# A change to a kernel

A Trainium2 kernel in raw Bass. Each change is traced through the code before it is run; then its result is given, and at the end why.

## The inputs

From the reference program:

~~~python
D_MODEL = 1024
BATCH = 1
SEQ = 256
DEPTH = 2
DEC_BATCH = 1
DEC_SEQ = 256
PAST_LEN = 128
GRID_W = 64
Q_BLOCK = 128
ROPE_THETA = 10000.0
EPS = 1e-6
N_HEADS_A = 8
N_KV_HEADS_A = 2
HEAD_DIM_A = 64
N_HEADS_B = 8
QK_NOPE_DIM = 64
QK_ROPE_DIM = 32
V_DIM_B = 64
Q_LORA = 256
KV_LORA = 128
WIDTH_A = N_HEADS_A * HEAD_DIM_A
WIDTH_B = N_HEADS_B * V_DIM_B
D_MIX = WIDTH_A + WIDTH_B
KV_WIDTH_A = N_KV_HEADS_A * HEAD_DIM_A
D_IN = WIDTH_A + 2 * KV_WIDTH_A + Q_LORA + KV_LORA + QK_ROPE_DIM
D_FF = 2816
CONV_W = 3
N_MOD = 6
kernel_name = "hybrid_gqa_mla_convffn_encoder"
_drawn_inputs = setup_inputs
def setup_inputs(seed: int = 0) -> dict:
    key = jax.random.key(seed)
    ks = jax.random.split(key, 24)
    f32 = jnp.float32
    def nrm(k, shape, scale):
        return jax.random.normal(k, shape, f32) * scale
    def gain(k, shape):
        return 1.0 + 0.02 * jax.random.normal(k, shape, f32)
    return {
        "x_prompt": nrm(ks[0], (BATCH, SEQ, D_MODEL), 1.0),
        "x_sample": nrm(ks[1], (DEC_BATCH, DEC_SEQ, D_MODEL), 1.0),
        "c_prompt": nrm(ks[2], (BATCH, D_MODEL), 1.0),
        "c_sample": nrm(ks[3], (DEC_BATCH, D_MODEL), 1.0),
        "w_ada": nrm(ks[4], (DEPTH, D_MODEL, N_MOD * D_MODEL), 0.02),
        "b_ada": nrm(ks[5], (DEPTH, N_MOD * D_MODEL), 0.01),
        "g_attn": gain(ks[6], (DEPTH, D_MODEL)),
        "w_in": nrm(ks[7], (DEPTH, D_MODEL, D_IN), D_MODEL ** -0.5),
        "g_q_a": gain(ks[8], (DEPTH, HEAD_DIM_A)),
        "g_k_a": gain(ks[9], (DEPTH, HEAD_DIM_A)),
        "g_cq": gain(ks[10], (DEPTH, Q_LORA)),
        "w_uq": nrm(ks[11], (DEPTH, Q_LORA, N_HEADS_B * (QK_NOPE_DIM + QK_ROPE_DIM)), Q_LORA ** -0.5),
        "g_ckv": gain(ks[12], (DEPTH, KV_LORA)),
        "w_ukv": nrm(ks[13], (DEPTH, KV_LORA, N_HEADS_B * (QK_NOPE_DIM + V_DIM_B)), KV_LORA ** -0.5),
        "g_out_a": gain(ks[14], (DEPTH, WIDTH_A)),
        "g_out_b": gain(ks[15], (DEPTH, WIDTH_B)),
        "w_o": nrm(ks[16], (DEPTH, D_MIX, D_MODEL), D_MIX ** -0.5),
        "g_ffn": gain(ks[17], (DEPTH, D_MODEL)),
        "w_up": nrm(ks[18], (DEPTH, D_MODEL, 2 * D_FF), D_MODEL ** -0.5),
        "conv_w": nrm(ks[19], (DEPTH, CONV_W, 2 * D_FF), CONV_W ** -0.5),
        "conv_b": nrm(ks[20], (DEPTH, 2 * D_FF), 0.01),
        "w_down": nrm(ks[21], (DEPTH, D_FF, D_MODEL), D_FF ** -0.5),
        "g_final": gain(ks[22], (D_MODEL,)),
    }
def setup_inputs(seed=0):
    import zlib
    import numpy as np
    out = dict(_drawn_inputs(seed))
    spreads = {}
    factors = {'g_attn': 8.0,
     'g_q_a': 8.0,
     'g_k_a': 8.0,
     'g_cq': 8.0,
     'g_ckv': 6.842,
     'g_out_a': 7.082,
     'g_out_b': 7.209,
     'g_ffn': 5.532,
     'conv_b': 8.0,
     'g_final': 2.821}
    for name, (base, spread) in spreads.items():
        noise = np.random.default_rng([zlib.crc32(name.encode()), seed]).standard_normal(out[name].shape)
        drawn = base * np.exp(spread * noise) if base else spread * noise
        out[name] = __import__('jax').numpy.asarray(drawn.astype(out[name].dtype))
    for name, factor in factors.items():
        out[name] = (out[name] * factor).astype(out[name].dtype)
    return out
~~~

## The kernel

This version passes the check below. Parts that the changes do not touch are left out, as marked.

~~~python
from contextlib import ExitStack
import concourse.bass as bass
import numpy as np
from concourse import mybir
F32 = mybir.dt.float32
F32R = mybir.dt.float32r
ALU = mybir.AluOpType
ACT = mybir.ActivationFunctionType
AX_X = mybir.AxisListType.X
P = 128
D_MODEL = 1024
DEPTH = 2
SEQ = 256
NSEQ = 2
T = NSEQ * SEQ
TT = T // P
KD = D_MODEL // P
# ... lines 18 to 20 left out
HEADS = 8
HD = 64
KV_HEADS = 2
NOPE = 64
ROT = 32
QK_B = NOPE + ROT
Q_LORA = 256
KV_LORA = 128
D_FF = 2816
FT = D_FF // P
N_MOD = 6
C_CQ = 0
C_CKV = C_CQ + Q_LORA
C_KR = C_CKV + KV_LORA
C_Q = C_KR + ROT
# ... lines 36 to 47 stand in the diff
S_UP, S_DOWN = [], []
_at = S_FFN
for _n in GROUPS:
    S_UP.append(_at)
    S_DOWN.append(_at + 2 * _n)
    _at += 2 * _n + KD
SLOTS = _at
# ... lines 55 to 57 left out
PC_GOUT = PC_GFFN + KD
PC_GCQ = PC_GOUT + KD
PC_GCKV = PC_GCQ + 2
PC_BADA = PC_GCKV + 1
PC_CW = PC_BADA + N_MOD * KD
PC_CB = PC_CW + 3 * 2 * FT
NPC = PC_CB + 2 * FT
SHIFT_A, SCALE_A, GATE_A, SHIFT_F, SCALE_F, GATE_F = range(N_MOD)
PAIRS = [("a", s, (p, p + 4)) for s in range(NSEQ) for p in range(4)]
PAIRS += [("b", s, (h, h + 1)) for s in range(NSEQ) for h in range(0, HEADS, 2)]
NP = len(PAIRS)
VW = HD + 1
S_BANK, PT_BANK, QT_BANK, O_BANK = (0, 2), 4, 6, 7
# ... lines 71 to 77 stand in the diff
ADA_RING = 4
HALVED = (4, 5, 6, 7, 8, 10)
# ... lines 80 to 88 stand in the diff
        plan += [(("up", g, i), S_UP[g] + 2 * i, n) for i, n in enumerate(ups[g])]
        plan += [(("down", g, m), S_DOWN[g] + m, n) for m, n in enumerate(downs[g])]
    plan = [((0,) + key, at, n) for key, at, n in plan]
    plan += [((1, "unit", i), SLOTS + S_WO - 1, 1) for i in range(1, KD + 1)]
# ... lines 93 to 96 left out
ADA_SLOT_AT = [0] * KD + [at for _, at, n in ADA_PLAN for _ in range(n)]
# ... lines 98 to 100 left out
def behind(k):
    at = ADA_SLOT_AT[k - ADA_RING]
# ... lines 103 to 112 left out
def plan_banks(L, count):
    use = {}
    def take(key, bank):
        use[key] = (bank, count[bank])
# ... lines 117 to 130 stand in the diff
    take("kat", 7)
    for k in range(KD):
        take(("ot", k), k % 4)
    for m in range(KD):
# ... lines 135 to 146 left out
def encoder_kernel(nc, x_t, c_t, c_rows, w_slots, shift_slots, ada_slots, params, g_qk, g_fin, tables, ident_d, y_t):
    ctx = ExitStack()
    with ctx:
# ... lines 150 to 152 left out
        def put(name, shape, dt=F32, at=None):
            size = 4 * int(np.prod(shape[1:]))
            if at is None:
                at = base[0]
                base[0] += (size + 31) // 32 * 32
            return nc.alloc_sbuf_tensor_at(name, shape, dt, offset=at)
        x = put("x", [P, KD, T])
        at_h = base[0]
        h_hi = put("h_hi", [P, KD, T], F32R)
        h_lo = put("h_lo", [P, KD, T], F32R)
# ... lines 163 to 166 left out
        w_hi = put("w_hi", [P, RING, SLOT], F32R)
        w_lo = put("w_lo", [P, RING, SLOT], F32R)
# ... lines 169 to 171 left out
        at_proj = base[0]
        proj = put("proj", [P, TT, D_IN])
        at_o = base[0]
# ... lines 175 to 180 left out
        par = put("par", [P, DEPTH, NPC])
# ... lines 182 to 184 left out
        ident = put("ident", [P, P])
        ones = put("ones", [P, P])
        eps = put("eps", [P, 1])
# ... lines 188 to 190 left out
        cg = put("cg", [P, 2, 2, HD])
        sg_t = put("sg_t", [P, 2, 2, HD])
        st_lat = put("st_lat", [P, 2, 8])
        st_qk = put("st_qk", [P, 2, 40])
# ... lines 195 to 197 left out
        va = put("va", [P, TT, KV_HEADS, VW])
        part = put("part", [P, 2, KD, NSEQ])
        unread = put("unread", [P, 6 * DEPTH])
        assert base[0] <= nc.sbuf_usable_end, base[0]
        qb = put("qb", [P, TT, HEADS, QK_B], at=at_h)
# ... lines 203 to 206 left out
        ct_hi = put("ct_hi", [P, 3, T], F32R, at=at_att)
        ct_lo = put("ct_lo", [P, 3, T], F32R, at=at_att + 6144)
# ... lines 209 to 211 left out
        ka_t = put("ka_t", [P, T], at=at_att + 24576)
        qb_tmp = put("qb_tmp", [P, TT, HEADS, ROT], at=at_att + 26624)
        junk_o = put("junk_o", [P, 512], at=at_cg)
        shift_row = put("shift_row", [NSEQ, SLOT], at=at_o)
# ... lines 216 to 224 stand in the diff
        ps = ctx.enter_context(nc.psum_tensor("ps", [P, 8, 512], F32))
        def qk_stat(r, h0, nh):
            return st_qk[:, r, :].rearrange("p (t h) -> p t h", t=TT)[:, :, h0:h0 + nh]
        cos_a = tab[:, 0, 0:2 * HD].rearrange("p (e d) -> p e d", e=2)
# ... lines 229 to 235 left out
        raw_landed = [sem(f"raw_landed{j}") for j in range(RING)]
# ... lines 237 to 245 left out
        full = [sem(f"bank_full{b}") for b in range(8)]
        free = [sem(f"bank_free{b}") for b in range(8)]
# ... lines 248 to 253 left out
        h_ready = sem("h_ready")
        sq_q = sem("sq_q")
        lat_sq = sem("lat_sq")
        lat_ready = sem("lat_ready")
        ct_hi_ready = sem("ct_hi_ready")
        ct_ready = sem("ct_ready")
        qk_sq = sem("qk_sq")
        qk_ms = sem("qk_ms")
        qk_root = sem("qk_root")
# ... lines 263 to 269 left out
        va_ready = sem("va_ready")
# ... lines 271 to 290 left out
        def bank(key):
            return USE[0][key][0]
        def n_use(L, key):
            return USE[L][key][1]
        def wait_full(eng, L, key, plus=0):
            eng.wait_ge(full[bank(key)], n_use(L, key) + 1 + plus)
        def wait_free(eng, L, key, plus=0):
            n = n_use(L, key) + plus
            if type(n) is not int or n > 0:
                eng.wait_ge(free[bank(key)], n)
# ... lines 301 to 305 left out
        def _(sp):
# ... lines 307 to 339 left out
        def _(pool):
# ... lines 341 to 360 left out
            for L in range(DEPTH):
# ... lines 362 to 379 left out
                pool.sem_inc(b_ready, 1)
                lo_slots(L * SLOTS + S_WO + 3, L * SLOTS + SLOTS)
        @block.tensor
        def _(pe):
            mm = nc.tensor.matmul
            pe.sem_inc(slot_free, RING - 1)
            def slot(L, s):
                pe.wait_ge(split_done, L * SLOTS + s + 1)
                return (L * SLOTS + s) % RING
            def product(out, stat, mov, first, last, release=0):
                hh = mm(out, stat[0], mov[0], start=first, stop=False)
                hl = mm(out, stat[0], mov[1], start=False, stop=False)
                if release >= 1:
                    hh.then_inc(slot_free, 1)
                if release >= 2:
                    hl.then_inc(slot_free, 1)
                return mm(out, stat[1], mov[0], start=False, stop=last)
# ... lines 397 to 399 left out
            def norm_sums(L, half):
# ... lines 401 to 405 left out
                if used > 0:
                    pe.wait_ge(free[6], used)
                for t in range(TT):
                    last = mm(ps[:, 6, t:t + 1], ssum[:, t * P:t * P + P], ones[:, 0:1], start=True, stop=True)
                last.then_inc(full[6], 1)
                pe.wait_ge(free[6], used + 1)
                pe.wait_ge(rstd_ready, n + 1)
                for t in range(TT):
                    last = mm(ps[:, 6, t * P:t * P + P], rstd[:, t:t + 1].broadcast_to([P, P]), ident[:], start=True, stop=True)
                last.then_inc(full[6], 1)
# ... lines 416 to 421 stand in the diff
                for t in range(TT):
                    last = nc.tensor.transpose(ps[:, k % 4, t * P:t * P + P], o_sb[:, t, k * P:k * P + P], ident[:])
                last.then_inc(full[k % 4], 1)
            def out_tile(L, m, ks, release):
                j = slot(L, S_WO + m)
                if 0 in ks:
                    wait_free(pe, L, ("wo", m))
# ... lines 429 to 432 left out
                if KD - 1 in ks:
                    last.then_inc(full[4 + m % 2], 1)
            def down_tile(L, g, m, ks, release):
# ... lines 436 to 445 left out
                if n - 1 in ks:
                    last.then_inc(full[bank(key)], 1)
            pe.wait_ge(const_ready, 1)
            pe.wait_ge(c_ready, 1)
            for k in range(KD):
                if k % 4 == 0:
                    pe.wait_ge(shift0_landed[k // 4], 16)
                for b in range(2):
                    last = mm(ps[0:NSEQ, b, :], cact[:, k, :], shift0[:, k, b * 512:(b + 1) * 512], start=(k == 0),
                              stop=(k == KD - 1))
                    if k == KD - 1:
                        last.then_inc(full[b], 1)
            pe.wait_ge(loaded, 16 * N_LOADS)
            pe.wait_ge(row_ready, 1)
            for j in range(KD):
                last = nc.tensor.transpose(ps[:, 7, 2 * j:2 * j + 2], shift_row[:, j * P:(j + 1) * P],
                                           ident[0:NSEQ, 0:NSEQ])
# ... lines 463 to 501 stand in the diff
                    if s == 0:
                        pe.wait_ge(ct_ready, 3 * L + 2)
# ... lines 504 to 513 stand in the diff
                    for t in range(TT):
                        key = ("ukv", s, t)
                        wait_free(pe, L, key)
                        product(ps[:, bank(key), :], [r[:, 2, t * P:t * P + P] for r in (ct_hi, ct_lo)],
                                [r[:, j, s * 512:s * 512 + 512] for r in (w_hi, w_lo)], True, True,
                                int(s == 0 and t == 0)).then_inc(full[bank(key)], 1)
                wait_free(pe, L, "kat")
                pe.wait_ge(qk_ready, len(QK_BLOCKS) * (L + 1))
                for t in range(TT):
                    last = nc.tensor.transpose(ps[:, 7, t * P:t * P + P], proj[:, t, C_K:C_K + P], ident[:])
                last.then_inc(full[7], 1)
                def fill(j, part):
# ... lines 526 to 531 stand in the diff
                        if group == "a":
                            last = nc.tensor.transpose(ps[:, QT_BANK, q * P:q * P + P],
                                                       proj[:, 2 * s + q, C_Q + heads[0] * P:C_Q + heads[0] * P + P],
                                                       ident[:])
# ... lines 536 to 539 left out
                                                       kb[:, 2 * s + q, heads[part], :], ident[:])
                    last.then_inc(qt_full, 1)
                def scores(j):
                    group, s, heads = PAIRS[j]
# ... lines 544 to 553 stand in the diff
                        for q in range(2):
                            if group == "a":
                                st, mv = qk_t[:, j % 2, u, 0, q * P:q * P + P], ka_t[:, s * SEQ:(s + 1) * SEQ]
                            else:
                                st, mv = qk_t[0:QK_B, j % 2, u, 0, q * P:q * P + P], qk_t[0:QK_B, j % 2, u, 1, :]
                            last = mm(ps[:, S_BANK[j % 2] + u, q * SEQ:(q + 1) * SEQ], st, mv, start=True, stop=True)
                    last.then_inc(s_full, 1)
                def prob_transposes(j):
                    if j == 0:
                        for t in range(2, TT):
                            key = ("ukv", 1, t)
                            pe.wait_ge(free[bank(key)], n_use(L, key) + 1)
                    pe.wait_ge(pt_ready, NP * L + j)
                    for u in range(2):
                        for q in range(2):
                            pe.wait_ge(exp_ready, 4 * (NP * L + j) + 2 * u + q + 1)
                            for k in range(2):
                                last = nc.tensor.transpose(ps[:, PT_BANK + u, k * SEQ + q * P:k * SEQ + q * P + P],
                                                           prob[:, j % 2, 2 * u + q, k * P:k * P + P], ident[:])
                    last.then_inc(pt_full, 1)
# ... lines 574 to 580 stand in the diff
                        for q in range(2):
                            for k in range(2):
                                v = va[:, 2 * s + k, u, :] if group == "a" else vb[:, 2 * s + k, heads[u], :]
                                c = (2 * u + q) * VW
# ... lines 585 to 614 left out
                for g, n in enumerate(GROUPS):
                    peeled = 0
                    if g == 0:
                        peeled = 1
                        for k in range(KD):
                            pe.wait_ge(h_ready, 16 * L + 8 + k + 1)
# ... lines 621 to 659 left out
        def _(act):
            A = nc.scalar.activation
# ... lines 662 to 672 left out
            def make_h(L, half):
                sh, sc = (SHIFT_A, SCALE_A) if half == 0 else (SHIFT_F, SCALE_F)
                act.wait_ge(mod_ready, max(ADA_NUMBER[(L, sc)], ADA_NUMBER.get((L, sh), 0)) + 2)
                for k in range(KD):
                    n = 16 * L + 8 * half + k
                    act.wait_ge(xn_ready, n + 1)
                    if n >= 2:
                        act.wait_ge(h_ready, n - 1)
                    for s in range(NSEQ):
                        c = slice(s * SEQ, (s + 1) * SEQ)
                        A(hf[:, k % 2, c], xn[:, k % 2, c], ACT.Identity, bias=mod[:, L, sh, k, s:s + 1],
                          scale=mod[:, L, sc, k, s:s + 1])
                    nc.scalar.drain()
                    nc.scalar.copy(h_hi[:, k, :], hf[:, k % 2, :]).then_inc(h_hi_ready, 1)
            def square_x(k, n):
                A(sq_x[:, n % 2, :], x[:, k, :], ACT.Square).then_inc(sq_ready, 1)
            def hi_slot(j, n, landed):
                act.wait_ge(slot_free, n + 1)
                act.wait_ge(raw_landed[j], landed)
                nc.scalar.copy(w_hi[:, j, :], w_raw[:, j, :]).then_inc(hi_done, 1)
            def split_hi(L, s):
                n = L * SLOTS + s
                if n < DEPTH * SLOTS:
                    hi_slot(n % RING, n, 16 * (n // RING + 1))
            def stats(g, s):
                for t in (2 * s, 2 * s + 1):
                    A(junk_o[:], o_sb[:, t, 512 * g:512 * g + 512], ACT.Square, scale=512 ** -0.5,
                      accum_out=st_o[:, 0, 2 * t + g:2 * t + g + 1])
                    nc.scalar.drain()
            def group_root(g):
                A(st_o[:, 1, g::2], st_o[:, 0, g::2], ACT.Sqrt, bias=eps[:]).then_inc(o_root, 1)
            def output_hi(L, k):
                wait_full(act, L, ("ot", k))
                A(h_hi[:, k, :], ps[:, k % 4, :], ACT.Identity,
                  scale=par[:, L, PC_GOUT + k:PC_GOUT + k + 1]).then_inc(ot_hi_ready, 1)
            act.wait_ge(c_landed, 32)
            A(cact[:], cact[:], ACT.Silu).then_inc(c_ready, 1)
            A(c_all[:], c_all[:], ACT.Silu).then_inc(c_rows_ready, 1)
# ... lines 711 to 716 left out
            for b in range(2):
                act.wait_ge(full[b], 1)
                nc.scalar.copy(shift_row[:, b * 512:(b + 1) * 512], ps[0:NSEQ, b, :])
            nc.scalar.drain()
            act.sem_inc(row_ready, 1)
            for b in range(2):
                act.sem_inc(free[b], 1)
            for s in range(3):
                split_hi(0, s)
# ... lines 726 to 778 stand in the diff
                    for t in tiles:
                        key = ("ukv", s, t)
                        wait_full(act, L, key)
                        to = kb[:, t, :, 0:NOPE] if s == 0 else vb[:, t, :, 0:HD]
                        nc.scalar.copy(to, ps[:, bank(key), :].rearrange("p (h d) -> p h d", h=HEADS)
                                       ).then_inc(free[bank(key)], 1)
# ... lines 785 to 788 left out
                act.sem_inc(free[7], 1)
                act.sem_inc(ka_ready, 1)
                def take_fill(j, part):
                    act.wait_ge(qt_full, FILLS * L + fills_before(j) + part + 1)
# ... lines 793 to 800 left out
                    act.sem_inc(qt_ready, 1)
                for i in range(-1, NP + 1):
# ... lines 803 to 821 left out
                    if 0 <= i < NP:
                        act.wait_ge(max_ready, NP * L + i + 1)
                        for c in range(4):
                            A(prob[:, i % 2, c, :], ps[:, S_BANK[i % 2] + c // 2, (c % 2) * SEQ:(c % 2 + 1) * SEQ],
                              ACT.Exp, bias=nmx[:, i, c:c + 1]).then_inc(exp_ready, 1)
# ... lines 827 to 854 left out
                for g, n in enumerate(GROUPS):
                    first = sum(GROUPS[:g])
                    with act.Fori(0, n // 2) as it:
                        for e in range(2):
                            tile = L * FT + first + e
                            for half in range(2):
# ... lines 861 to 863 left out
                                A(u_sb[:, e, half, :], ps[:, bank(key), :], ACT.Identity,
                                  bias=par[:, L, bass.ds(ft + PC_CB, 1)],
                                  scale=par[:, L, bass.ds(ft + (PC_CW + 2 * FT), 1)]).then_inc(mid_tap, 1)
# ... lines 867 to 890 left out
        def _(dve):
            V = nc.vector
            taken = [KD]
            def ada_at(L, key):
                for _ in range(ADA_TAKES.get((L,) + key, 0)):
                    (ada_half_slot if taken[0] // KD in HALVED else ada_slot)(taken[0] // KD, taken[0] % KD)
                    taken[0] += 1
# ... lines 898 to 915 left out
            def ada_half_slot(n, q):
# ... lines 917 to 921 left out
                for t in range(2):
                    for s in range(NSEQ):
                        V.scalar_tensor_tensor(out=ada_prod[:, 512 * s:512 * s + 512],
                                               in0=ada_raw[:, q % 4, 512 * t:512 * t + 512], scalar=1.0,
                                               in1=ps[:, 6 + s, :], op0=ALU.mult, op1=ALU.mult,
                                               accum_out=part[:, half, 2 * (q % 4) + t, s:s + 1])
# ... lines 928 to 933 left out
            def finish(L, v, total):
                m = mod[:, L, v, :, :]
                bias = par[:, L, PC_BADA + v * KD:PC_BADA + (v + 1) * KD]
# ... lines 937 to 979 left out
            def output_lo(L, k):
# ... lines 981 to 985 left out
                dve.sem_inc(free[k % 4], 1)
                dve.sem_inc(ot_ready, 1)
            def add_square(n):
# ... lines 989 to 991 left out
                dve.sem_inc(sq_q, 1)
            def update_x(L, key, k, v, plus=0, done=True):
# ... lines 994 to 1003 left out
                dve.sem_inc(free[bank(key)], 1)
                if done:
                    dve.sem_inc(x_upd, 1)
            dve.sem_inc(ada_used, 4)
# ... lines 1008 to 1014 left out
            dve.sem_inc(ssum_ready, 1)
            dve.wait_ge(full[7], 1)
            finish(0, SHIFT_A, ps[:, 7, 0:2 * KD].rearrange("p (k s) -> p k s", s=2))
            dve.sem_inc(free[7], 1)
            for L in range(DEPTH):
# ... lines 1020 to 1022 left out
                for w in range(2):
                    g = gqk[:, L, w:w + 1, :]
                    V.tensor_tensor(cg[:, w], cos_a, g.broadcast_to([P, 2, HD]), ALU.mult)
                    for hf_ in range(2):
                        def quarter(ap, f):
                            return ap.rearrange("p e (s f d) -> p e s f d", s=2, f=2)[:, :, :, f, :]
                        V.tensor_tensor(quarter(sg_t[:, w], hf_), quarter(sin_a, hf_),
                                        quarter(g, 1 - hf_).broadcast_to([P, 2, 2, HD // 4]), ALU.mult)
                ada_at(L, ("in", 0))
                dve.wait_ge(lat_sq, L + 1)
# ... lines 1033 to 1044 stand in the diff
                                        rot_view(sin_b[:, e:e + 1, :], f).broadcast_to([P, 2, 2, ROT // 4]), ALU.mult)
                for e in range(2):
# ... lines 1047 to 1094 stand in the diff
                        dve.wait_ge(s_full, NP * L + i + 1)
                        V.tensor_reduce(out=nmx[:, i, :], in_=ps[:, b:b + 2, :].rearrange("p u (q k) -> p (u q) k", q=2),
                                        op=ALU.max, axis=AX_X, negate=True).then_inc(max_ready, 1)
                    if 0 <= i - 2 < NP:
# ... lines 1099 to 1105 left out
                        for u in range(2):
                            col = heads[u] * HD + (512 if group == "b" else 0)
# ... lines 1108 to 1110 left out
                        dve.sem_inc(o_done, 1)
# ... lines 1112 to 1131 left out
                dve.sem_inc(ssum_ready, 1)
                normalise(L, 1)
                c_half[0] = None
                for g, n in enumerate(GROUPS):
                    first = sum(GROUPS[:g])
                    def tile(i, quad):
                        e = i % 2
                        at = 4 * quad + (first + i)
# ... lines 1140 to 1174 left out
                dve.sem_inc(ssum_ready, 1)
            assert taken[0] == N_ADA, taken
            root_inverse(2 * DEPTH)
            dve.wait_ge(full[6], USES[6] + 2)
            for k in range(KD):
                V.scalar_tensor_tensor(out=x[:, k, :], in0=x[:, k, :], scalar=gfin[:, k:k + 1], in1=ps[:, 6, :],
                                       op0=ALU.mult, op1=ALU.mult).then_inc(y_done, 1)
# ... lines 1182 to 1196 left out
def _pack(inp):
# ... lines 1198 to 1211 left out
    slots = np.zeros((DEPTH, SLOTS, P, SLOT), np.float32)
    w_in = f["w_in"]
    wa, kva = HEADS * HD, KV_HEADS * HD
    order = []
    base_cq = wa + 2 * kva
    order += list(range(base_cq, base_cq + Q_LORA + KV_LORA + ROT))
    for p in range(4):
        for g in range(2):
# ... lines 1220 to 1228 stand in the diff
    v = f["w_ukv"].reshape(DEPTH, P, HEADS, 2, HD).transpose(0, 1, 3, 2, 4)
    slots[:, S_UKV] = v.reshape(DEPTH, P, SLOT)
    def by_column_tile(w, k):
        n = w.shape[2] // P
# ... lines 1233 to 1235 left out
    first = 0
# ... lines 1237 to 1243 left out
    par = [_columns(f["g_attn"], KD), _columns(f["g_ffn"], KD),
# ... lines 1245 to 1266 left out
~~~

## The check

Each version is built for the chip and then run in the instruction-level simulator with its race detector on. The run must end, and the outputs must be finite and agree with the reference within bounds. A version can fail by a data race, a semaphore race, a deadlock, NaN or inf, wrong values, a read of memory that it has not written, or a refusal by the build. The simulator fills memory that was never written with NaN and refuses most reads of bytes that still belong to an earlier tile.

## Change 1, to the kernel above

~~~diff
--- before.py
+++ after.py
@@ -36,12 +36,14 @@
 C_K = C_Q + HEADS * HD
 C_V = C_K + KV_HEADS * HD
 D_IN = C_V + KV_HEADS * HD
-CHUNKS = [(C_CQ, 256), (C_CKV, 160), (C_Q, 256), (C_Q + 256, 256), (C_K, 256)]
+CHUNKS = [(C_CQ, Q_LORA + KV_LORA + ROT, 2), (C_Q, HEADS * HD, 2), (C_K, 2 * KV_HEADS * HD, 4)]
+S_CHUNK = [0, KD // 2, KD]
+LAT_BANK = (2, 3, 2)
 SLOT = 1024
 RING = 4
 GROUPS = [8, 8, 6]
 S_IN = 0
-S_UQ = S_IN + 2 * len(CHUNKS)
+S_UQ = S_IN + 10
 S_UKV = S_UQ + 2
 S_WO = S_UKV + 1
 S_FFN = S_WO + KD
@@ -71,7 +73,7 @@
 def fills_before(j):
     return sum(1 if PAIRS[i][0] == "a" else 2 for i in range(j))
 FILLS = fills_before(NP)
-QK_BLOCKS = [(0, 0, 4), (0, 4, 4), (1, 8, 2)]
+QK_BLOCKS = [(0, 0, 8), (1, 8, 2)]
 ORDER = [(0, SCALE_A), (0, GATE_A), (0, SHIFT_F), (0, SCALE_F), (0, GATE_F),
          (1, SHIFT_A), (1, SCALE_A), (1, GATE_A), (1, SCALE_F), (1, SHIFT_F), (1, GATE_F)]
 ADA_NUMBER = {v: n for n, v in enumerate(ORDER)}
@@ -80,9 +82,9 @@
 def ada_half(n, q):
     return (n + q // 4) % 2
 def ada_plan():
-    plan = [(("in", 0), 4, 1), (("in", 1), 8, 1), (("in", 2), 9, 1)]
+    plan = [(("in", 0), 2, 4)]
     plan += [(("unit", i), S_WO - 1, 1) for i in range(1, NP + 1)]
-    plan += [(("wo", m), S_WO + m, 1) for m in range(1, 6)]
+    plan += [(("wo", m), S_WO + m, 1) for m in range(1, 5)]
     ups = [[1] * 8, [1, 2, 1, 2, 1, 2, 1, 1], [2, 1, 1, 1, 1, 1]]
     downs = [[0, 1, 1, 1, 1, 1, 1, 1], [0, 1, 1, 1, 1, 1, 1, 1], [0] * 8]
     for g in range(len(GROUPS)):
@@ -117,14 +119,17 @@
         count[bank] += 1
     take("norm1", 6)
     take("rstd1", 6)
-    for c in range(len(CHUNKS)):
-        for t in range(TT):
-            take(("proj", c, t), t)
+    for t in range(TT):
+        take(("proj", 0, t), t)
+    for t in range(TT):
+        take(("proj", 1, t), 4 + t)
+    for b in range(2):
+        take(("kv", b), b)
     for j in range(3):
-        take(("lat", j), 4 + j)
+        take(("lat", j), LAT_BANK[j])
     for s in range(2):
         for t in range(TT):
-            take(("uq", s, t), t)
+            take(("uq", s, t), 4 + t)
     for s in range(2):
         for t in range(TT):
             take(("ukv", s, t), 4 + t % 2)
@@ -216,9 +221,10 @@
         xn = put("xn", [P, 2, T], at=at_o)
         hf = put("hf", [P, 2, T], at=at_o + 4096)
         sq_x = put("sq_x", [P, 2, T], at=at_o + 10240)
-        sq_qk = put("sq_qk", [P, TT, 4 * HD], at=at_o)
-        rope_tmp = put("rope_tmp", [P, TT, 4 * HD], at=at_o + 4096)
         junk = put("junk", [P, 512], at=at_o + 14336)
+        sq_qk = put("sq_qk", [P, TT, HEADS * HD], at=at_o)
+        rope_tmp = put("rope_tmp", [P, TT, HEADS * HD], at=at_o + 8192)
+        sq_k = put("sq_k", [P, TT, P], at=at_proj)
         u_sb = put("u_sb", [P, 2, 2, T], at=at_proj)
         sil = put("sil", [P, 2, T], at=at_proj + 8192)
         af = put("af", [P, 2, T], at=at_proj + 12288)
@@ -416,6 +422,11 @@
                 if next_key:
                     wait_free(pe, L, next_key)
                     keep_warm(bank(next_key), NORM_WARM)
+            def latent_transposes(L, i):
+                wait_free(pe, L, ("lat", i))
+                for t in range(TT):
+                    last = nc.tensor.transpose(ps[:, LAT_BANK[i], t * P:t * P + P], proj[:, t, i * P:i * P + P], ident[:])
+                last.then_inc(full[LAT_BANK[i]], 1)
             def output_transposes(L, k):
                 pe.wait_ge(o_ready, 2 * L + k // 4 + 1)
                 wait_free(pe, L, ("ot", k))
@@ -463,39 +474,40 @@
             last.then_inc(full[7], 1)
             for L in range(DEPTH):
                 norm_sums(L, 0)
-                for c, (col, width) in enumerate(CHUNKS):
-                    if c == len(CHUNKS) - 1:
+                def part(c, j, k, t, out, first, last, release=0):
+                    _, width, n = CHUNKS[c]
+                    w = [r[:, j, k % n * width:(k % n + 1) * width] for r in (w_hi, w_lo)]
+                    return product(out, [r[:, k, t * P:t * P + P] for r in (h_hi, h_lo)], w, first, last, release)
+                for c in range(2):
+                    for k in range(KD):
+                        if k % 2 == 0:
+                            j = slot(L, S_IN + S_CHUNK[c] + k // 2)
+                        if c == 0:
+                            pe.wait_ge(h_ready, 16 * L + k + 1)
+                        for t in range(TT):
+                            key = ("proj", c, t)
+                            if k == 0:
+                                wait_free(pe, L, key)
+                            last = part(c, j, k, t, ps[:, bank(key), 0:CHUNKS[c][1]], k == 0, k == KD - 1,
+                                        int(k % 2 == 0 and t == 0))
+                            if k == KD - 1:
+                                last.then_inc(full[bank(key)], 1)
+                for t in range(TT):
+                    if t % 2 == 0:
+                        wait_free(pe, L, ("kv", t // 2))
+                    for k in range(KD):
+                        if t == 0 and k % 4 == 0:
+                            slot(L, S_IN + S_CHUNK[2] + k // 4)
+                        j = (L * SLOTS + S_IN + S_CHUNK[2] + k // 4) % RING
+                        last = part(2, j, k, t, ps[:, t // 2, t % 2 * 256:t % 2 * 256 + 256], k == 0, k == KD - 1,
+                                    int(k == 0 and t == 0))
+                    if t % 2 == 1:
+                        last.then_inc(full[t // 2], 1)
+                    if t == 1:
                         pe.wait_ge(lat_ready, L + 1)
-                        for j in range(3):
-                            wait_free(pe, L, ("lat", j))
-                            for t in range(TT):
-                                last = nc.tensor.transpose(ps[:, 4 + j, t * P:t * P + P], proj[:, t, j * P:j * P + P], ident[:])
-                            last.then_inc(full[4 + j], 1)
-                    halves = [0, 0]
-                    def part(k, t, first, last, release=0):
-                        j = halves[k // 4]
-                        w = [r[:, j, (k % 4) * width:(k % 4 + 1) * width] for r in (w_hi, w_lo)]
-                        st = [r[:, k, t * P:t * P + P] for r in (h_hi, h_lo)]
-                        return product(ps[:, t, 0:width], st, w, first, last, release)
-                    if c == 0:
-                        for k in range(KD):
-                            if k % 4 == 0:
-                                halves[k // 4] = slot(L, S_IN + k // 4)
-                            pe.wait_ge(h_ready, 16 * L + k + 1)
-                            for t in range(TT):
-                                if k == 0:
-                                    wait_free(pe, L, ("proj", c, t))
-                                last = part(k, t, k == 0, k == KD - 1, int(k == 0 and t == 0))
-                                if k == KD - 1:
-                                    last.then_inc(full[t], 1)
-                    else:
-                        for t in range(TT):
-                            wait_free(pe, L, ("proj", c, t))
-                            for k in range(KD):
-                                if t == 0 and k % 4 == 0:
-                                    halves[k // 4] = slot(L, S_IN + 2 * c + k // 4)
-                                last = part(k, t, k == 0, k == KD - 1, 2 * int(k == 0 and t == 0))
-                            last.then_inc(full[t], 1)
+                        for i in range(2):
+                            latent_transposes(L, i)
+                latent_transposes(L, 2)
                 width = 4 * QK_B
                 for s in range(2):
                     j = slot(L, S_UQ + s)
@@ -504,10 +516,10 @@
                     for t in range(TT):
                         wait_free(pe, L, ("uq", s, t))
                         for k in range(2):
-                            last = product(ps[:, t, 0:width], [r[:, k, t * P:t * P + P] for r in (ct_hi, ct_lo)],
+                            last = product(ps[:, 4 + t, 0:width], [r[:, k, t * P:t * P + P] for r in (ct_hi, ct_lo)],
                                            [r[:, j, k * width:(k + 1) * width] for r in (w_hi, w_lo)], k == 0, k == 1,
                                            (1 + int(s == 0)) * int(k == 0 and t == 0))
-                        last.then_inc(full[t], 1)
+                        last.then_inc(full[4 + t], 1)
                 def expand_kv(s):
                     j = slot(L, S_UKV)
                     pe.wait_ge(ct_ready, 3 * L + 3)
@@ -526,6 +538,9 @@
                     group, s, heads = PAIRS[j]
                     n = FILLS * L + fills_before(j) + part
                     pe.wait_ge(qt_ready, n)
+                    if j == 0:
+                        key = ("uq", 1, QT_BANK - 4)
+                        pe.wait_ge(free[QT_BANK], n_use(L, key) + 1)
                     if group == "b" and j == NP // 2 and part == 0:
                         pe.wait_ge(b_ready, L + 1)
                     for q in range(2):
@@ -544,10 +559,11 @@
                     pe.wait_ge(qt_ready, FILLS * L + fills_before(j + 1))
                     if j == 0:
                         pe.wait_ge(ka_ready, L + 1)
-                    if j < 2:
-                        for t in range(S_BANK[j], S_BANK[j] + 2):
-                            key = ("uq", 1, t)
-                            pe.wait_ge(free[bank(key)], n_use(L, key) + 1)
+                    if j == 0:
+                        for b in range(2):
+                            pe.wait_ge(free[b], n_use(L, ("kv", b)) + 1)
+                    elif j == 1:
+                        pe.wait_ge(ct_ready, 3 * L + 3)
                     else:
                         pe.wait_ge(exp_ready, 4 * (NP * L + j - 1))
                     for u in range(2):
@@ -574,7 +590,7 @@
                 def outputs(j):
                     group, s, heads = PAIRS[j]
                     if j == 0:
-                        pe.wait_ge(va_ready, L + 1)
+                        pe.wait_ge(va_ready, 2 * L + 2)
                     pe.wait_ge(o_done, NP * L + j)
                     pe.wait_ge(pt_ready, NP * L + j + 1)
                     for u in range(2):
@@ -726,53 +742,49 @@
             for L in range(DEPTH):
                 root_of_norm(n_use(L, "norm1") + 1, 2 * L)
                 make_h(L, 0)
-                split_hi(L, 3)
-                for c, (col, width) in enumerate(CHUNKS):
-                    for t in range(TT):
-                        wait_full(act, L, ("proj", c, t))
-                        if col == C_K:
-                            nc.scalar.copy(proj[:, t, C_K:C_V], ps[:, t, 0:P])
-                            nc.scalar.copy(va[:, t, :, 0:HD], ps[:, t, P:2 * P].rearrange("p (g d) -> p g d", g=2))
-                            nc.scalar.drain()
-                            act.sem_inc(free[t], 1)
-                        else:
-                            nc.scalar.copy(proj[:, t, col:col + width], ps[:, t, 0:width]).then_inc(free[t], 1)
-                    if col == C_K:
-                        act.sem_inc(va_ready, 1)
-                    if c == 1:
-                        nc.scalar.drain()
-                        for t in range(TT):
-                            A(junk[:, 0:Q_LORA], proj[:, t, C_CQ:C_CQ + Q_LORA], ACT.Square, scale=Q_LORA ** -0.5,
-                              accum_out=st_lat[:, 0, t:t + 1])
-                            nc.scalar.drain()
-                            A(junk[:, 0:KV_LORA], proj[:, t, C_CKV:C_CKV + KV_LORA], ACT.Square,
-                              scale=KV_LORA ** -0.5, accum_out=st_lat[:, 0, 4 + t:5 + t])
-                            nc.scalar.drain()
-                        A(st_lat[:, 1, :], st_lat[:, 0, :], ACT.Sqrt, bias=eps[:]).then_inc(lat_sq, 1)
-                    if c >= 2:
-                        w, h0, nh = QK_BLOCKS[c - 2]
-                        n = len(QK_BLOCKS) * L + c - 2
-                        nc.scalar.drain()
-                        A(sq_qk[:, :, 0:nh * HD], proj[:, :, C_Q + h0 * HD:C_Q + (h0 + nh) * HD],
-                          ACT.Square).then_inc(qk_sq, 1)
-                        act.wait_ge(qk_ms, n + 1)
-                        A(qk_stat(1, h0, nh), qk_stat(0, h0, nh), ACT.Sqrt, bias=eps[:],
-                          scale=1.0 / HD).then_inc(qk_root, 1)
-                    if c == len(CHUNKS) - 2:
-                        for j in range(3):
-                            wait_full(act, L, ("lat", j))
-                            A(ct_hi[:, j, :], ps[:, 4 + j, :], ACT.Identity,
-                              scale=par[:, L, PC_GCQ + j:PC_GCQ + j + 1]).then_inc(ct_hi_ready, 1)
-                    if c < len(CHUNKS) - 1:
-                        for s in range(2):
-                            split_hi(L, 2 * c + 4 + s)
+                for s in range(3, 7):
+                    split_hi(L, s)
+                for t in range(TT):
+                    wait_full(act, L, ("proj", 0, t))
+                    A(junk[:, 0:Q_LORA], ps[:, t, 0:Q_LORA], ACT.Square, scale=Q_LORA ** -0.5,
+                      accum_out=st_lat[:, 0, t:t + 1])
+                    nc.scalar.drain()
+                    A(junk[:, 0:KV_LORA], ps[:, t, Q_LORA:Q_LORA + KV_LORA], ACT.Square, scale=KV_LORA ** -0.5,
+                      accum_out=st_lat[:, 0, 4 + t:5 + t])
+                    nc.scalar.drain()
+                A(st_lat[:, 1, :], st_lat[:, 0, :], ACT.Sqrt, bias=eps[:]).then_inc(lat_sq, 1)
+                for s in range(7, 11):
+                    split_hi(L, s)
+                def root_of_heads(b):
+                    _, h0, nh = QK_BLOCKS[b]
+                    act.wait_ge(qk_ms, len(QK_BLOCKS) * L + b + 1)
+                    A(qk_stat(1, h0, nh), qk_stat(0, h0, nh), ACT.Sqrt, bias=eps[:], scale=1.0 / HD).then_inc(qk_root, 1)
+                def latent_hi(i):
+                    wait_full(act, L, ("lat", i))
+                    A(ct_hi[:, i, :], ps[:, LAT_BANK[i], :], ACT.Identity,
+                      scale=par[:, L, PC_GCQ + i:PC_GCQ + i + 1]).then_inc(ct_hi_ready, 1)
+                for t in range(TT):
+                    wait_full(act, L, ("proj", 1, t))
+                    A(sq_qk[:, t, :], ps[:, 4 + t, :], ACT.Square).then_inc(qk_sq, 1)
+                split_hi(L, 11)
+                root_of_heads(0)
+                for i in range(2):
+                    latent_hi(i)
+                for b in range(2):
+                    wait_full(act, L, ("kv", b))
+                    kv2 = ps[:, b, :].rearrange("p (t c) -> p t c", t=2)
+                    A(sq_k[:, 2 * b:2 * b + 2, :], kv2[:, :, 0:P], ACT.Square).then_inc(qk_sq, 1)
+                    nc.scalar.copy(va[:, 2 * b:2 * b + 2, :, 0:HD],
+                                   kv2[:, :, P:2 * P].rearrange("p t (g d) -> p t g d", g=2)).then_inc(va_ready, 1)
+                latent_hi(2)
+                root_of_heads(1)
                 for s in range(2):
                     split_hi(L, S_UQ + 2 + s)
                 for s in range(2):
                     for t in range(TT):
                         wait_full(act, L, ("uq", s, t))
-                        A(qb[:, t, 4 * s:4 * s + 4, :], ps[:, t, 0:4 * QK_B].rearrange("p (h d) -> p h d", h=4),
-                          ACT.Identity, scale=QK_B ** -0.5).then_inc(free[t], 1)
+                        A(qb[:, t, 4 * s:4 * s + 4, :], ps[:, 4 + t, 0:4 * QK_B].rearrange("p (h d) -> p h d", h=4),
+                          ACT.Identity, scale=QK_B ** -0.5).then_inc(free[4 + t], 1)
                     if s == 0:
                         split_hi(L, S_UQ + 4)
                 def take_kv(s, tiles):
@@ -1033,12 +1045,12 @@
                 V.reciprocal(st_lat[:, 0, :], st_lat[:, 1, :])
                 V.drain()
                 for t in range(TT):
-                    V.tensor_scalar(proj[:, t, C_CQ:C_CKV], proj[:, t, C_CQ:C_CKV], st_lat[:, 0, t:t + 1], None, ALU.mult)
-                    V.tensor_scalar(proj[:, t, C_CKV:C_KR], proj[:, t, C_CKV:C_KR], st_lat[:, 0, 4 + t:5 + t], None,
+                    V.tensor_scalar(proj[:, t, C_CQ:C_CKV], ps[:, t, C_CQ:C_CKV], st_lat[:, 0, t:t + 1], None, ALU.mult)
+                    V.tensor_scalar(proj[:, t, C_CKV:C_KR], ps[:, t, C_CKV:C_KR], st_lat[:, 0, 4 + t:5 + t], None,
                                     ALU.mult)
                 V.drain()
                 dve.sem_inc(lat_ready, 1)
-                kr = proj[:, :, C_KR:C_KR + ROT]
+                kr = ps[:, 0:TT, C_KR:C_KR + ROT]
                 for e in range(2):
                     for f in range(2):
                         V.tensor_tensor(rot_view(kr_tmp[:, e::2, :], f), rot_view(kr[:, e::2, :], 1 - f),
@@ -1047,48 +1059,68 @@
                     V.tensor_tensor(kr_rot[:, e::2, :], kr[:, e::2, :], cos_b[:, e:e + 1, :].broadcast_to([P, 2, ROT]),
                                     ALU.mult)
                 V.drain()
+                for t in range(TT):
+                    dve.sem_inc(free[t], 1)
                 V.tensor_tensor(kr_rot[:], kr_rot[:], kr_tmp[:], ALU.add).then_inc(kr_ready, 1)
-                for n, (w, h0, nh) in enumerate(QK_BLOCKS, len(QK_BLOCKS) * L):
-                    dve.wait_ge(qk_sq, n + 1)
+                def latent_lo(i):
+                    dve.wait_ge(ct_hi_ready, 3 * L + i + 1)
+                    V.scalar_tensor_tensor(out=ct_lo[:, i, :], in0=ps[:, LAT_BANK[i], :],
+                                           scalar=par[:, L, PC_GCQ + i:PC_GCQ + i + 1],
+                                           in1=ct_hi[:, i, :].bitcast(F32), op0=ALU.mult, op1=ALU.subtract)
+                    V.drain()
+                    dve.sem_inc(free[LAT_BANK[i]], 1)
+                    dve.sem_inc(ct_ready, 1)
+                def head_tile(b, t):
+                    if b == 0:
+                        return ps[:, 4 + t, :]
+                    return ps[:, t // 2, t % 2 * 256:t % 2 * 256 + P]
+                def rotate(b):
+                    w, h0, nh = QK_BLOCKS[b]
+                    def view(ap, f):
+                        return ap.rearrange("p (h s f d) -> p h s f d", s=2, f=2, d=HD // 4)[:, :, :, f, :]
+                    for t in range(TT):
+                        if b == 0:
+                            dve.wait_ge(qk_sq, 6 * L + t + 1)
+                        elif t % 2 == 0:
+                            dve.wait_ge(va_ready, 2 * L + t // 2 + 1)
+                        for f in range(2):
+                            tb = sg_t[:, w, t % 2:t % 2 + 1, :].rearrange("p o (s f d) -> p o s f d", s=2, f=2)[:, :, :, f, :]
+                            V.tensor_tensor(view(rope_tmp[:, t, 0:nh * HD], f), view(head_tile(b, t), 1 - f),
+                                            tb.broadcast_to([P, nh, 2, HD // 4]), ALU.mult)
+                    V.drain()
+                    for t in range(TT):
+                        xv = head_tile(b, t).rearrange("p (h d) -> p h d", d=HD)
+                        V.tensor_tensor(xv, xv, cg[:, w, t % 2:t % 2 + 1, :].broadcast_to([P, nh, HD]), ALU.mult)
                     V.tensor_reduce(out=qk_stat(0, h0, nh),
-                                    in_=sq_qk[:, :, 0:nh * HD].rearrange("p t (h d) -> p t h d", d=HD),
+                                    in_=(sq_qk if b == 0 else sq_k)[:].rearrange("p t (h d) -> p t h d", d=HD),
                                     op=ALU.add, axis=AX_X)
                     V.drain()
                     dve.sem_inc(qk_ms, 1)
-                    blk = proj[:, :, C_Q + h0 * HD:C_Q + (h0 + nh) * HD]
                     for t in range(TT):
-                        for f in range(2):
-                            def view(ap, f):
-                                return ap.rearrange("p (h s f d) -> p h s f d", s=2, f=2, d=HD // 4)[:, :, :, f, :]
-                            tb = sg_t[:, w, t % 2:t % 2 + 1, :].rearrange("p o (s f d) -> p o s f d", s=2, f=2)[:, :, :, f, :]
-                            V.tensor_tensor(view(rope_tmp[:, t, 0:nh * HD], f), view(blk[:, t, :], 1 - f),
-                                            tb.broadcast_to([P, nh, 2, HD // 4]), ALU.mult)
+                        V.tensor_tensor(head_tile(b, t), head_tile(b, t), rope_tmp[:, t, 0:nh * HD], ALU.add)
+                def scale_heads(b):
+                    w, h0, nh = QK_BLOCKS[b]
+                    dve.wait_ge(qk_root, len(QK_BLOCKS) * L + b + 1)
+                    V.reciprocal(qk_stat(0, h0, nh), qk_stat(1, h0, nh))
                     V.drain()
                     for t in range(TT):
-                        xv = blk[:, t, :].rearrange("p (h d) -> p h d", d=HD)
-                        V.tensor_tensor(xv, xv, cg[:, w, t % 2:t % 2 + 1, :].broadcast_to([P, nh, HD]), ALU.mult)
-                    V.drain()
-                    V.tensor_tensor(blk, blk, rope_tmp[:, :, 0:nh * HD], ALU.add)
-                    dve.wait_ge(qk_root, n + 1)
-                    V.reciprocal(qk_stat(0, h0, nh), qk_stat(1, h0, nh))
-                    V.drain()
-                    blk4 = blk.rearrange("p t (h d) -> p t h d", d=HD)
-                    V.tensor_tensor(blk4, blk4, st_qk[:, 0, :].rearrange("p (t h o) -> p t h o", t=TT, o=1)[
-                        :, :, h0:h0 + nh, :].broadcast_to([P, TT, nh, HD]), ALU.mult)
+                        V.tensor_tensor(proj[:, t, C_Q + h0 * HD:C_Q + (h0 + nh) * HD].rearrange("p (h d) -> p h d", d=HD),
+                                        head_tile(b, t).rearrange("p (h d) -> p h d", d=HD),
+                                        st_qk[:, 0, :].rearrange("p (t h o) -> p t h o", t=TT, o=1)[:, t, h0:h0 + nh, :]
+                                        .broadcast_to([P, nh, HD]), ALU.mult)
                     V.drain()
                     dve.sem_inc(qk_ready, 1)
-                    if n % len(QK_BLOCKS) == 0:
-                        ada_at(L, ("in", 1))
-                    if n % len(QK_BLOCKS) == 1:
-                        for j in range(3):
-                            dve.wait_ge(ct_hi_ready, 3 * L + j + 1)
-                            V.scalar_tensor_tensor(out=ct_lo[:, j, :], in0=ps[:, 4 + j, :],
-                                                   scalar=par[:, L, PC_GCQ + j:PC_GCQ + j + 1],
-                                                   in1=ct_hi[:, j, :].bitcast(F32), op0=ALU.mult, op1=ALU.subtract)
-                            V.drain()
-                            dve.sem_inc(free[4 + j], 1)
-                            dve.sem_inc(ct_ready, 1)
-                        ada_at(L, ("in", 2))
+                rotate(0)
+                scale_heads(0)
+                for t in range(TT):
+                    dve.sem_inc(free[4 + t], 1)
+                for i in range(2):
+                    latent_lo(i)
+                rotate(1)
+                latent_lo(2)
+                scale_heads(1)
+                for b in range(2):
+                    dve.sem_inc(free[b], 1)
                 for i in range(NP + 2):
                     if i < NP:
                         b = S_BANK[i % 2]
@@ -1220,9 +1252,10 @@
             order += list(range((p + 4 * g) * HD, (p + 4 * g + 1) * HD))
     order += list(range(wa, wa + 2 * kva))
     w_in = w_in[:, :, order]
-    for c, (col, width) in enumerate(CHUNKS):
-        v = w_in[:, :, col:col + width].reshape(DEPTH, 2, 4, P, width).transpose(0, 1, 3, 2, 4)
-        slots[:, S_IN + 2 * c:S_IN + 2 * c + 2, :, 0:4 * width] = v.reshape(DEPTH, 2, P, 4 * width)
+    for c, (col, width, n) in enumerate(CHUNKS):
+        v = w_in[:, :, col:col + width].reshape(DEPTH, KD // n, n, P, width).transpose(0, 1, 3, 2, 4)
+        at = S_IN + S_CHUNK[c]
+        slots[:, at:at + KD // n, :, 0:n * width] = v.reshape(DEPTH, KD // n, P, n * width)
     width = 4 * QK_B
     v = f["w_uq"].reshape(DEPTH, 2, P, 2, width).transpose(0, 3, 2, 1, 4)
     slots[:, S_UQ:S_UQ + 2, :, 0:2 * width] = v.reshape(DEPTH, 2, P, 2 * width)
~~~

### Trace

1. Hunks in order.
- Constants: `CHUNKS` becomes three entries (widths 416, 512, 256, with 2, 2, 4 k-tiles per slot). New `S_CHUNK` and `LAT_BANK = (2, 3, 2)`; `S_UQ` stays 10.
- `QK_BLOCKS` has two entries. The ada plan takes 4 at "in" and 4 at "wo".
- `plan_banks`: proj 0 in banks 0-3, proj 1 in 4-7, kv in 0-1, lat in 2, 3, 2, uq in 4-7.
- SBUF: `sq_qk` and `rope_tmp` grow to 8192 B each at `at_o`; `sq_k` is new, at `at_proj`.
- PE: `latent_transposes`, new projection loops, uq banks, and new waits in `fill`, `scores`, `outputs`.
- ACT: statistics and squares read PSUM; only V goes to `va`; `va_ready` counts 2 per layer and `qk_sq` 6.
- DVE: latents scaled out of PSUM; rotation done in place in PSUM; `scale_heads` writes `proj`.
- `_pack`: the slot layout follows the chunks.

2. Do slots and packing agree? Chunk 0 has 8/2 = 4 slots of 2*416 = 832 floats, chunk 1 has 4 of 1024, chunk 2 has 2 of 4*256 = 1024. `S_CHUNK = [0, 4, 8]`, so slots 0-9 are filled and uq starts at 10. `_pack` uses the same `at` and `n`, and `part` reads `k % n * width`. They agree.

3. Is a slot freed too early? `slot_free` starts at 3, and slot m needs m+1. The first product of slots 0-3 gives 7, which admits slot 6 over slot 2. Slots 4-7 give 11, admitting slot 10 over 6. Chunk 2 adds only one at k=0, t=0, giving 12, which admits slot 11 over 7 while 8 and 9 are in use. uq s=0 adds two, giving 14: slot 13 over 9. Each displaced slot is already consumed by then.

4. Can ACT's splits block PE? Before its first projection wait ACT splits 3..6; slot 6 needs 7, which arrives at slot 3's first product, itself needing split 3. Splits 7..10 need at most 11, from slot 7. Split 11 needs 12, from the first kv product, which waits `free[0]` given by DVE after the kr reads. No cycle.

5. Ada counts: 3+16+5 = 24 before, 4+16+4 = 24 now, so the halved numbers (4 onward) still begin in the FFN. Takes 8..11 come at ("in", 0), after the normalised tiles; the loads for 12..15 sit behind slot 10 by `behind`, whose rest is left out. Nothing before that take on DVE needs a slot past those ACT splits before `make_h`.

6. Banks. Lat 0 takes bank 2 after proj 0's t=2 is freed; lat 2 waits for DVE `latent_lo(0)`. DVE reaches it after `rotate(0)` and `scale_heads(0)`, which need `qk_sq` and ACT's `root_of_heads(0)`; ACT does that before `latent_hi(0)`. No cycle. kv tiles 0 and 1 share bank 0, but tile 0's group is finished when tile 1's start clears the bits, so the PSUM rule of the Trainium skill is kept. `scale_heads(1)` precedes `free[0]` and `free[1]`, which `scores(0)` waits for.

7. PSUM operands on DVE: `V.tensor_tensor(xv, xv, cg...)`, the add with `rope_tmp` and the final multiply each have one PSUM tensor input and fp32 output. Legal by the skill's PSUM page. The in-place multiply is followed by the reduce and a drain before the add.

8. `rope_tmp` spans `at_o+8192` to `at_o+16384` and covers `junk` at +14336. ACT's junk writes are drained before `lat_sq`, for which DVE waits before rotating. `sq_qk` covers xn and hf; ACT writes it after `wait_full(("proj", 1, t))`, behind every `h_ready`. Both overlays are ordered.

9. What does `sq_k` cover? It is [P, 4, 128] fp32 at `at_proj`: 2048 bytes, floats 0..511. `proj` begins at the same address with rows of D_IN = 1184 floats, so floats 0..511 are `proj[:, 0, 0:512]`. The columns are C_CQ = 0, C_CKV = 256, C_KR = 384, C_Q = 416. The overlay therefore covers tile 0's latents, the dead kr columns, and also 96 columns of tile 0's query, 416..511.

10. First half, b=0: ACT writes `sq_k[:, 0:2, :]`, floats 0..255. PE reads those in `latent_transposes` 0 and 1. ACT has passed `latent_hi(0)` and `latent_hi(1)`, which wait for those transposes. This half is ordered.

11. Second half, b=1: ACT writes `sq_k[:, 2:4, :]`, floats 256..511, after `wait_full(act, L, ("kv", 1))`. PE raises that at t=3, then runs `latent_transposes(L, 2)`, which reads `proj[:, 0, 256:384]`, floats 256..383. ACT's wait for lat 2, `latent_hi(2)`, comes after the write. Does anything else hold ACT back? The only waits between are kv 0 and kv 1, both raised before the transposes; and PE's transposes wait only for `free[2]`. So the write and the read of floats 256..383 are unordered.

12. The query columns: DVE `scale_heads(0)` writes `proj[:, 0, 416:928]` after `qk_root`. ACT raises `qk_root` in `root_of_heads(0)` and then moves on through lat 0, lat 1, kv 0 and kv 1, all produced by PE, none waiting for `scale_heads(0)`. DVE meets ACT again only at `va_ready` in `rotate(1)`. Hence ACT's write to floats 416..511 and DVE's write are unordered as well.

13. Does any order give right numbers? If ACT writes last, tile 0's query heads hold squares of keys when `fill` transposes them. If DVE writes last, the reduce of `sq_k` in `rotate(1)` sums query values as squares for t=3. Both orders are wrong, so the overlap is a real fault.

14. Remaining places: `va_ready` 2L+2 before `outputs(0)` matches two increments per layer. `rotate(1)` reads `sq_k` behind `va_ready`, raised by the ACT instruction after the square; ACT's queue is strict FIFO. `fill(0)` waits for uq's release of bank 6. `scores(1)` waits `ct_ready` 3L+3, after DVE's reads of banks 2 and 3. These close.

15. Weighing: the race in steps 11 and 12 arises in layer 0, before any output exists, and no semaphore orders either pair on any schedule. The wrong values of step 13 would show only later. The forecast is that the race detector stops the run on the bytes shared by `sq_k` and `proj`.

Verdict before the run: it fails with a data race (chance of passing: 3 in 100).

### Result

The version failed with a data race.

~~~text
RaceCondition: Single-core race (core 0)
WRITE(sq_k_105) without proper synchronization with prior op WRITE(proj_60) which is DVE instruction #98, but this WRITE is only synchronized with DVE instructions through #92.
Prior Instruction I-8242 : DVE TensorTensor out=[dt.float32@proj_60_set+416:[[4736, 128], [1, 512]]] in=[dt.float32@ps_set+2048:[[4096, 128], [1, 512]], dt.float32@st_qk_79_set:[[80, 128], [1, 8], [0, 64]]] op=AluOpType.mult 
Current Instruction I-6045 : ACT Activation wait:S[bank_full1]>=3 out=[dt.float32@sq_k_105_set+256:[[512, 128], [1, 256]]] in=[dt.float32@ps_set+512:[[4096, 128], [256, 2], [1, 128]], 0, 1, 0] func=ActivationFunctionType.Square  update:S[qk_sq]++1
~~~

## Trying a fix

Steps 9 and 12 found it: `sq_k` at `at_proj` covers floats 416 to 511 of `proj`. The message pairs DVE's TensorTensor write at `proj` +416 (#98) with ACT's Square write at `sq_k` +256, after `bank_full1` reaches 3; DVE is known only through #92. Moving `sq_k` off `proj` also mends step 11.

~~~diff
--- before.py
+++ after.py
@@ -225,5 +225,5 @@
         sq_qk = put("sq_qk", [P, TT, HEADS * HD], at=at_o)
         rope_tmp = put("rope_tmp", [P, TT, HEADS * HD], at=at_o + 8192)
-        sq_k = put("sq_k", [P, TT, P], at=at_proj)
+        sq_k = put("sq_k", [P, TT, P], at=at_o)
         u_sb = put("u_sb", [P, 2, 2, T], at=at_proj)
         sil = put("sil", [P, 2, T], at=at_proj + 8192)
~~~

`sq_k` now lies on the first 2048 bytes of `sq_qk`. DVE's reduce of `sq_qk` is drained before `qk_ms`, and `root_of_heads(0)` waits for that count before ACT writes `sq_k`. `rope_tmp` starts 8192 bytes in, so it stays clear, and DVE reduces `sq_k` before its attention output work. No space or count changes. The remaining risk is a fault hidden behind this race, likely in a bank or slot wait on left-out lines. Chance of passing: 80 in 100.

The patched version passed the check.

The run confirms that moving `sq_k` to `at_o` removes the reported race and that no further fault shows under the check; the patched version was not run on a chip. The patch cures the fault and adds no wait: `act.wait_ge(qk_ms, len(QK_BLOCKS) * L + b + 1)` already holds ACT until the reduce of `sq_qk` is drained. Nothing of the change is given up. What else is placed at `at_o`, such as the buffer of the attention output that the try names, stands partly on left-out lines, so for that buffer the order with `sq_k` rests on the run.

## Why change 1 failed

The rule comes from the message: a later write must be synchronized with an earlier one by another engine on the bytes that they share. Before the change, key squares went to `sq_qk` at `at_o`, outside `proj`, and ACT waited for `qk_ms` of one block before it squared the next.

A chip would be harmed: the Trainium skill's architecture page calls the engines independent and unsynced access a real hazard. The damage that step 13 describes follows from the code; it was not run.

The trace in hindsight. The forecast was right. Steps 9 and 12 decided it: the overlay reaches the query columns, and ACT does not wait for `scale_heads(0)`.

Step 12 is false in "DVE meets ACT again only at `va_ready` in `rotate(1)`". After `scale_heads(0)` comes `latent_lo(0)`, with `dve.wait_ge(ct_hi_ready, 3 * L + i + 1)`, which ACT raises. There DVE waits for ACT, not ACT for DVE, and the increment precedes the `sq_k` write, so the race stands.

The result settles the query-column pair. Step 11's pair, ACT's write against PE's read of floats 256..383, is not named by the message. The patched version does not have it, because `sq_k` leaves `proj`. Step 5 rested partly on left-out lines of `behind`.

To carry over. When a change places a scratch buffer over a larger tensor's base, compute the element range against that tensor's row length and column map. Then check, for every engine that reads or writes those columns while they are live, that program order with a drain where needed, a wait, or a chain of waits through other engines orders it with the writes and the reads of the scratch buffer.
